# A change to a kernel

A Trainium2 kernel in Tile. Each change is traced through the code before it is run; then its result is given, and at the end why.

## The inputs

From the reference program:

~~~python
D_MODEL = 1024
BATCH = 1
SEQ = 512
DEPTH = 1
D_RNN = 1344
RNN_BLOCKS = 16
RNN_BLOCK_W = D_RNN // RNN_BLOCKS
RNN_CONV_W = 4
LRU_C = 8.0
N_HEADS = 16
N_KV = 4
HEAD_DIM = 64
GROUP = N_HEADS // N_KV
CMP_LEN = 32
CMP_STRIDE = 16
CMP_HIDDEN = 128
SEL_LEN = 64
N_SELECT = 16
WINDOW = 512
Q_BLOCK = 64
D_FF = 3 * D_MODEL
FFN_CONV_W = 3
EPS = 1e-6
NEG = -1e30
FORCE = 1e6
kernel_name = 'hybrid_rglru_nsa_convffn'
_drawn_inputs = setup_inputs
def setup_inputs(seed: int = 0) -> dict:
    key = jax.random.key(seed)
    k = jax.random.split(key, 28)
    def nrm(kk, shape, scale):
        return jax.random.normal(kk, shape, jnp.float32) * scale
    d, hd = D_MODEL, HEAD_DIM
    n_in = 2 * D_RNN + N_HEADS * hd + 6 * N_KV * hd + 3 * N_HEADS + 2 * d
    u = jax.random.uniform(k[9], (D_RNN,), jnp.float32, 0.9, 0.999)
    sg = u ** (1.0 / LRU_C)
    lam = jnp.log(sg) - jnp.log1p(-sg)
    return {
        'x': nrm(k[0], (BATCH, SEQ, d), 1.0),
        'norm1_g': 1.0 + nrm(k[1], (d,), 0.02),
        'w_in': nrm(k[2], (d, n_in), d ** -0.5),
        'rnn_conv_w': nrm(k[3], (RNN_CONV_W, D_RNN), RNN_CONV_W ** -0.5),
        'rnn_conv_b': nrm(k[4], (D_RNN,), 0.02),
        'rg_w_a': nrm(k[5], (RNN_BLOCKS, RNN_BLOCK_W, RNN_BLOCK_W), RNN_BLOCK_W ** -0.5),
        'rg_b_a': nrm(k[6], (D_RNN,), 0.02),
        'rg_w_x': nrm(k[7], (RNN_BLOCKS, RNN_BLOCK_W, RNN_BLOCK_W), RNN_BLOCK_W ** -0.5),
        'rg_b_x': nrm(k[8], (D_RNN,), 0.02),
        'lru_lambda': lam,
        'w_rnn_out': nrm(k[10], (D_RNN, d), D_RNN ** -0.5),
        'q_norm_g': 1.0 + nrm(k[11], (hd,), 0.02),
        'k_cmp_norm_g': 1.0 + nrm(k[12], (hd,), 0.02),
        'k_slc_norm_g': 1.0 + nrm(k[13], (hd,), 0.02),
        'k_win_norm_g': 1.0 + nrm(k[14], (hd,), 0.02),
        'cmp_pe_k': nrm(k[15], (CMP_LEN, hd), 0.1),
        'cmp_w1_k': nrm(k[16], (CMP_LEN * hd, CMP_HIDDEN), (CMP_LEN * hd) ** -0.5),
        'cmp_w2_k': nrm(k[17], (CMP_HIDDEN, hd), CMP_HIDDEN ** -0.5),
        'cmp_pe_v': nrm(k[18], (CMP_LEN, hd), 0.1),
        'cmp_w1_v': nrm(k[19], (CMP_LEN * hd, CMP_HIDDEN), (CMP_LEN * hd) ** -0.5),
        'cmp_w2_v': nrm(k[20], (CMP_HIDDEN, hd), CMP_HIDDEN ** -0.5),
        'w_attn_out': nrm(k[21], (N_HEADS * hd, d), (N_HEADS * hd) ** -0.5),
        'w_out': nrm(k[22], (d, d), d ** -0.5),
        'norm2_g': 1.0 + nrm(k[23], (d,), 0.02),
        'w_up': nrm(k[24], (d, 2 * D_FF), d ** -0.5),
        'ffn_conv_w': nrm(k[25], (FFN_CONV_W, 2 * D_FF), FFN_CONV_W ** -0.5),
        'ffn_conv_b': nrm(k[26], (2 * D_FF,), 0.02),
        'w_down': nrm(k[27], (D_FF, d), D_FF ** -0.5),
    }
def setup_inputs(seed=0):
    import zlib
    import numpy as np
    out = dict(_drawn_inputs(seed))
    spreads = {}
    factors = {'norm1_g': 6.662,
     'rg_b_a': 24.75,
     'rg_b_x': 8.0,
     'q_norm_g': 8.0,
     'k_cmp_norm_g': 50.155,
     'k_slc_norm_g': 8.0,
     'k_win_norm_g': 8.0,
     'cmp_pe_k': 8.0,
     'cmp_pe_v': 27.536,
     'norm2_g': 15.532,
     'ffn_conv_b': 15.375,
     'rnn_conv_b': 3.635}
    for name, (base, spread) in spreads.items():
        noise = np.random.default_rng([zlib.crc32(name.encode()), seed]).standard_normal(out[name].shape)
        drawn = base * np.exp(spread * noise) if base else spread * noise
        out[name] = jnp.asarray(drawn.astype(out[name].dtype))
    for name, factor in factors.items():
        out[name] = (out[name] * factor).astype(out[name].dtype)
    return out
~~~

## The kernel

This version passes the check below. Parts that the changes do not touch are left out, as marked.

~~~python
from contextlib import ExitStack, nullcontext
import numpy as np
import concourse.bass as bass
import concourse.tile as tile
from concourse import mybir
F32 = mybir.dt.float32
F32R = mybir.dt.float32r
I32 = mybir.dt.int32
AF = mybir.ActivationFunctionType
ALU = mybir.AluOpType
AX = mybir.AxisListType
PSUM = bass.MemoryType.PSUM
S = 512
D = 1024
D_RNN = 1344
D_FF = 3072
CH = 126
NCH = 11
NEG = -8e30
EPS = 1e-6
KO = D // 128
FC = D_FF // 128
P_G1, P_G2, P_KS, P_KW, P_KC, P_QG = 0, 8, 16, 17, 18, 19
P_CW, P_CB, P_BA, P_BX, P_LAM = 20, 64, 75, 86, 97
P_FW, P_FB = 108, 252
NP_ = 300
C_ID, C_ONE, C_MASK, C_CM, C_C01, C_BO, C_RM, C_HL = 0, 128, 256, 768, 896, 1024, 1026, 1030
NC_ = 1032
FILLS = [("q", 2), ("q", 3), ("qn", 1), ("k", 1), ("mga", 0), ("mga", 1), ("q", 4), ("q", 5), ("kf", 2), ("qn", 2),
         ("v", 1), ("mga", 2), ("q", 6), ("mga", 3), ("q", 7), ("qn", 3)]
FILLS += [("mga", 4), ("kf", 3)] + [("mga", c) for c in range(5, 8)] + [("mgr", c) for c in range(8)]
FILL_RATE = 1.8
PRO = 5
FILL_MORE = {(0, 0): 2, (0, 1): 1.5, (1, 5): 0.8, (4, 0): 0.8, (4, 1): 1.5, (4, 2): 1.2, (4, 3): 0.5, (7, 3): 1, (8, 0): 2, (12, 1): 2, (15, 1): 1}
FILL_CP = 1.2
LAG = 2
STEPS = (1, 1, 2, 2, 0, 0)
CMP_AT, CSTEP = 3, 4
MS_L0, MS_L, KL1, KL2, QN_L = 4, 3, 12, 14, 6
MS1, RT1, SQ_W = 3, 8, 4
VP0 = (2, 2)
HPRI = 200
WARM = 9
DVE_LO = (("q", 0), ("w1v", 0))
NPL = 6
DLAST = 2
SUM_AT, SUM_RATE = 20, ((43, 1.0), (66, 2.4), (82, 16.0), (116, 2.0), (999, 3.0))
WLEAD = 2
EARLY = "mmSSSmmSSmmm"
RNN_STEPS = ("rx0 rx1 rx2 rx3 rg0 rx4 rx5 rg1 scan0 rgate0 rgate1 rg2 rgate2 rgate3 rx6 gelu0 rx7 rgate4 rgate5 rg3 "
             "scan1 rx8 rx9 rgate6 rx10 rgate7 gelu1 rgate8 rg4 rg5 scan2 rgate9 gelu2")
RNN_STEPS = [(s.rstrip("0123456789"), int(s.lstrip("abcdefghijklmnopqrstuvwxyz"))) for s in RNN_STEPS.split()]
MERGE = ("roa0 roa1 roa2 rob0 a0 a1 roa3 b0 b1 roa4 rob1 a2 b2 roa5 a3 b3 roa6 rob2 a4 b4 a5 b5 roa7 rob3 "
# ... lines 54 to 78 left out
PLAN = weight_plan()
WIDX = {(n, c): i for i, (n, c, _) in enumerate(PLAN)}
def drain(g):
    while True:
        try:
            next(g)
        except StopIteration as e:
            return e.value
def rows(c):
    return min(CH, D_RNN - CH * c)
class Kern:
    def __init__(self, tc, nc, a, out):
        self.tc, self.nc, self.a, self.out = tc, nc, a, out
        self.wpos = 0
        self.wpri = 0
        self.pool_lo = False
        self.wready = {}
        self.sum_steps = self.sums()
        self.sum_at = SUM_AT
        self.sum_done = NPL - 1
        self.rp2 = None
    def wtiles(self, rp=None, one=True):
        one = one and rp is not None
        raw = (rp or self.wp).tile([128, 1024], F32, name="wraw", bufs=1 if one else 2)
        hi = self.wp.tile([128, 1024], F32R, name="whi", bufs=3)
        lo = self.wp.tile([128, 1024], F32R, name="wlo", bufs=3)
        return raw, hi, lo
    def _wprep(self, i, rp=None, pri=None):
        nc = self.nc
        name, c, n = PLAN[i]
        more = self.rp2 if rp is None and i % 2 else None
        if name == "w2":
            raw = self.ea.tile([128, n], F32, name="w2r")
            hi, lo = (self.wp.tile([128, 1024], F32R, name=t, bufs=3) for t in ("whi", "wlo"))
        else:
            raw, hi, lo = self.wtiles(rp or more, more is None)
        w = self.a["w"][i, :, :n]
        if name in ("u1", "u2", "u3"):
            while self.sum_done < c:
                next(self.sum_steps)
            s = lambda n: self.ws[c][32 * n:32 * n + 32].rearrange("r (p x) -> (r p) x", p=4)
            q = {"u1": ((0, 512, w[:, 0:512]), (512, 1024, s(3))),
                 "u2": ((0, 512, s(0)), (512, 1024, s(1))),
                 "u3": ((0, 512, s(2)), (512, 1024, w[:, 512:1024]))}[name]
        else:
            q = ((0, n, w),)
        for o, e, src in q:
            dma = nc.sync.dma_start(raw[:, o:e], src)
        while self.sum_at <= i:
            with self.tc.issue_after(dma.ins):
                next(self.sum_steps, None)
            self.sum_at += next(r for n, r in SUM_RATE if self.sum_at < n)
        with self.tc.high_priority(self.wpri if pri is None else pri):
            self.last_hi = nc.scalar.copy(hi[:, :n], raw[:, :n])
            if self.pool_lo and (name, c) not in DVE_LO:
                for o in range(0, n, 256):
                    e = slice(o, min(o + 256, n))
                    nc.gpsimd.tensor_sub(lo[:, e], raw[:, e], hi[:, e].bitcast(F32))
            else:
                e = 512 if name == "rob" else n
                nc.vector.tensor_sub(lo[:, :e], raw[:, :e], hi[:, :e].bitcast(F32))
        if name == "rob":
            r = rows(NCH - 1)
            b = lambda x: x[:r, 512:].rearrange("p (m b c) -> p m b c", m=2, b=2)[:, :, 1]
            with self.tc.high_priority(HPRI):
                nc.vector.tensor_sub(b(hi), b(raw), b(hi).bitcast(F32))
        if name == "rg" and n == 1024:
            x = hi[:, 512:]
            with self.tc.high_priority(HPRI):
                nc.scalar.activation(x, x.bitcast(F32), AF.Copy, scale=self.cc[:, C_HL:C_HL + 1])
                nc.vector.scalar_tensor_tensor(x, lo[:, 512:].bitcast(F32), self.cc[:, C_HL + 1:C_HL + 2],
                                               x.bitcast(F32), ALU.mult, ALU.add)
        self.wready[(name, c)] = (hi, lo)
    def w(self, name, c, ahead=1):
        i = WIDX[(name, c)]
        while self.wpos <= min(i + ahead, len(PLAN) - 1):
            self._wprep(self.wpos)
            self.wpos += 1
        return self.wready.pop((name, c))
    def mm3(self, ps, wt, cols, rhs, first, last, rows=128):
        nc = self.nc
        wh, wl = (w[:rows, cols] for w in wt)
        xh, xl = (x[:rows] for x in rhs)
        nc.tensor.matmul(ps, wh, xh, start=first, stop=False)
        nc.tensor.matmul(ps, wh, xl, start=False, stop=False)
        nc.tensor.matmul(ps, wl, xh, start=False, stop=last)
    def proj_g(self, name, c):
        wt = self.w(name, c)
        ps = self.mmps()
        for k in range(KO):
            self.mm3(ps, wt, slice(128 * k, 128 * k + 128), (self.xh[:, k], self.xl[:, k]), k == 0, k == KO - 1)
            yield
        return ps
    def mmps(self):
        if self.early is None:
            return self.ps.tile([128, S], F32, name="mm", bufs=self.mmb)
        tag = EARLY[self.early]
        self.early += 1
        return self.ps.tile([128, S], F32, name="em", tag={"m": "mm", "S": "S"}[tag], bufs={"m": 2, "S": 3}[tag])
    def proj(self, name, c):
        return drain(self.proj_g(name, c))
    def split(self, hi, lo, src):
        self.nc.scalar.copy(hi, src)
        self.nc.vector.tensor_sub(lo, src, hi.bitcast(F32))
    def rsqrt(self, y, m, t):
        v = self.nc.vector
        v.tensor_scalar(y.bitcast(I32), m.bitcast(I32), -0.5, 1597463007.0, op0=ALU.mult, op1=ALU.add)
        v.tensor_mul(t, y, y)
        v.tensor_mul(t, t, m)
        v.scalar_tensor_tensor(t, t, -10.0 / 3, t, ALU.add, ALU.mult)
        v.scalar_tensor_tensor(y, t, 5.0, y, ALU.add, ALU.mult)
        v.tensor_mul(t, y, y)
        v.scalar_tensor_tensor(t, t, -0.5 * (3.0 / 8) ** 3, m, ALU.mult, ALU.mult)
        v.scalar_tensor_tensor(y, t, 1.5 * 3.0 / 8, y, ALU.add, ALU.mult)
    def norm_in(self, k, x, gcol):
        nc = self.nc
        g = self.pp[:, gcol + k:gcol + k + 1]
        nc.scalar.activation(self.xh[:, k], x, AF.Copy, scale=g)
        return nc.vector.scalar_tensor_tensor(self.xl[:, k], x, g, self.xh[:, k].bitcast(F32), ALU.mult, ALU.subtract)
    def norm_sq(self, k, x, pool):
        nc = self.nc
        if k == 0:
            self.sqa = pool.tile([128, S], F32, name="sqa")
            nc.scalar.activation(self.sqa, x, AF.Square)
        else:
            sq = pool.tile([128, S], F32, name="sq", bufs=2)
            nc.scalar.activation(sq, x, AF.Square)
            nc.gpsimd.tensor_tensor(self.sqa, self.sqa, sq, ALU.add)
    def build(self):
        tc, nc, a = self.tc, self.nc, self.a
        tp = lambda name, **kw: tc.tile_pool(name=name, bufs=1, reuse_waits="tile", **kw)
        L = ExitStack()
        with L:
            L.enter_context(tp("rpad", side="right")).tile([128, 56], F32, name="rpad")
# ... lines 213 to 215 left out
            drp = self.drp = L.enter_context(tc.tile_pool(name="drp", bufs=1, space=bass.MemoryType.DRAM))
            self.mg = {}
            for n in ("mga", "mgr"):
                for c in range(8):
                    self.mg[n, c] = drp.tile([128, S], F32, name=f"{n}{c}")
            self.pp = self.cst.tile([128, NP_], F32, name="pp")
            self.cc = self.cst.tile([128, NC_], F32, name="cc")
            self.ones = self.cst.tile([128, 128], F32R, name="ones")
            self.rstd = self.cst.tile([128, S], F32, name="rstd")
            self.rstdt = self.cst.tile([128, 4], F32, name="rstdt")
            nc.scalar.dma_start(self.pp[:, P_G1:P_G1 + KO], a["pp"][:, P_G1:P_G1 + KO])
            self.ident = self.cc[:, C_ID:C_ID + 128]
            self.xh = xp.tile([128, KO, S], F32R, name="xh")
            self.xl = xp.tile([128, KO, S], F32R, name="xl")
            R2 = ExitStack()
            with R2:
                with tp("at") as self.at, ExitStack() as at_ps, tc.manual_schedule(engines={mybir.EngineType.PE}):
# ... lines 233 to 235 left out
                    with tp("ea1", side="right") as self.ea:
                        pss = self.norm1()
                    with tp("ea2", side="right") as self.ea:
                        self.before_heads(pss)
                    self.early = None
                    otp = R2.enter_context(tp("otp", side="right"))
                    self.ot = otp.tile([128, KO, S], F32, name="ot")
# ... lines 243 to 252 left out
                self.ma = mgp.tile([128, KO, S], F32, name="ma")
                PB = ExitStack()
# ... lines 255 to 258 left out
            with tp("hgp", side="right") as self.hgp:
                self.hgh, self.hgl = {}, {}
                self.wpri = HPRI
                with tp("rnn") as self.rn:
                    self.rnn()
                self.wpri = 0
                with tp("mrg") as self.mr:
                    self.mh = self.mr.tile([128, KO, S], F32R, name="mh")
                    self.ml = self.mr.tile([128, KO, S], F32R, name="ml")
                    self.merge()
                    self.xn = mgp.tile([128, KO, S], F32, name="xn", tag="ma")
# ... lines 270 to 273 left out
    def run(self, g):
        while True:
            try:
                next(g)
            except StopIteration as e:
                return e.value
            self.tick()
    def norm1(self):
# ... lines 282 to 285 left out
        x = at.tile([128, KO, S], F32, name="x")
        msp = self.ps.tile([128, S], F32, name="msp", tag="O", bufs=1)
        warm = self.ea.tile([128, S], F32R, name="warm")
        nc.vector.memset(warm.bitcast(F32), 0.0)
        wt = [self.wtiles(), self.wtiles()]
        n = 256
        c = [slice(n * j, n * j + n) for j in range(4)]
        for j in range(4):
            for i in range(2):
                nc.sync.dma_start(wt[i][0][:, c[j]], a["w"][i, :, c[j]])
                nc.sync.dma_start(x[:, 2 * j + i], a["x"][:, 2 * j + i])
        nc.sync.dma_start(self.pp[:, KO:], a["pp"][:, KO:])
        for _ in range(WARM):
            nc.tensor.matmul(msp, warm[:, 0:128], warm, start=True, stop=True)
        nc.vector.memset(self.ones.bitcast(F32), 1.0)
        pss = [self.mmps() for _ in range(2)]
        for j in range(4):
            for i in range(2):
                k = 2 * j + i
                raw, hi, lo = wt[i]
                self.split(hi[:, c[j]], lo[:, c[j]], raw[:, c[j]])
                xl = self.norm_in(k, x[:, k], P_G1)
                if i == 1:
                    for kk in (k - 1, k):
                        for ps, w in zip(pss, wt):
                            self.mm3(ps, w[1:], slice(128 * kk, 128 * kk + 128), (self.xh[:, kk], self.xl[:, kk]),
                                     kk == 0, kk == KO - 1)
                if k == KO - 1:
                    self._wprep(2, self.ea, 20)
                    nc.sync.dma_start(self.cc, a["cc"])
        self.wpos = 3
        sqa = at.tile([128, S], F32, name="sqa")
        for k in range(KO):
            if k == SQ_W:
                self._wprep(3)
                self.wpos = 4
            sq = sqa if k == 0 else at.tile([128, S], F32, name="sq", bufs=3)
            with self.tc.issue_after(self.last_hi.ins):
                nc.scalar.activation(sq, x[:, k], AF.Square)
            if k:
                with self.tc.issue_after(xl.ins):
                    nc.vector.tensor_tensor(sqa, sqa, sq, ALU.add)
        self.rstd2t = self.cst.tile([128, 4], F32, name="rstd2t")
        e = at.tile([128, 4, 128], F32, name="rse")
        def token_rstd():
            ms = msp[:, 0:8].rearrange("p (t c) -> p t c", t=4)
            for t in range(4):
                nc.tensor.matmul(ms[:, t], sqa[:, 128 * t:128 * t + 128], self.cc[:, C_ONE:C_ONE + 2],
                                 start=True, stop=True)
            m = at.tile([128, 4], F32, name="rsm")
            w = at.tile([128, 4], F32, name="rsw")
            with self.tc.high_priority(HPRI):
                nc.vector.tensor_scalar(m, ms[:, :, 0], 1.0 / D, EPS, op0=ALU.mult, op1=ALU.add)
                self.rsqrt(self.rstdt, m, w)
                nc.scalar.copy(e, self.rstdt.rearrange("p (t o) -> p t o", o=1).to_broadcast([128, 4, 128]))
            nc.vector.scalar_tensor_tensor(self.rstd2t, self.rstdt, 1.0 / 64, self.rstdt, ALU.mult, ALU.mult)
        def row_rstd():
            pt = self.ps.tile([128, S], F32, name="T", bufs=2)
            for t in range(4):
                nc.tensor.transpose(pt[:, 128 * t:128 * t + 128], e[:, t], self.ident)
            with self.tc.high_priority(HPRI):
                nc.scalar.copy(self.rstd, pt)
        self.later(KO + MS1, token_rstd)
        self.later(KO + RT1, row_rstd)
        for c in range(2):
            pss.append(self.run(self.proj_g("vc", c)))
        return pss
    def before_heads(self, pss):
        nc, at = self.nc, self.at
        self.gkq = self.cst.tile([128, 3], F32, name="gkq")
        nc.vector.tensor_scalar(self.gkq, self.pp[:, P_KS:P_KS + 3], self.pp[:, P_QG:P_QG + 1], None, op0=ALU.mult)
        self.G = at.tile([128, 4, 48], F32, name="G")
        self.kfull, self.kraw, self.qs, self.rq, self.V, self.qms = {}, {}, {}, {}, {}, {}
        self.compress_in("k", pss[:2])
        self.compress_in("v", pss[2:])
# ... lines 361 to 364 left out
        for g in range(2):
            for x in range(2):
                self.later(1, lambda g=g, x=x: self.k_fin(g, x))
        self.run(self.compress_hid("v"))
        self.run(self.q_proj(1))
        self.later(4, lambda: self.q_norm(0))
        v = self.v_pair0()
        c = self.compress_out()
# ... lines 373 to 377 left out
        self.run(v)
    def later(self, n, f, short=False):
        self.queue.append([n, f, short])
    def tick(self):
        for e in self.queue:
            e[0] -= 1
        self.due(0 if self.gather else len(self.queue))
    def due(self, n):
        while self.queue and self.queue[0][0] <= 0 and (n or not self.queue[0][2]):
            n -= self.queue[0][2]
            self.queue.pop(0)[1]()
    def short_ps(self, shape):
        tag, n = ("S", 3) if self.gather else ("T", 2)
        return self.ps.tile(shape, F32, name="sp", tag=tag, bufs=n)
# ... lines 392 to 395 left out
        def fill(n):
            due[0] += n
            while due[0] >= 1:
                due[0] -= 1
                next(fills, None)
                self.tick()
        S0 = self.scores(0)
        for _ in range(6):
# ... lines 404 to 412 left out
        def mid():
            self.due(1)
            next(cs, None)
# ... lines 416 to 433 left out
    def fills(self):
        nc = self.nc
        for kind, c in FILLS:
# ... lines 437 to 447 left out
            else:
                ps = yield from self.proj_g(kind, c)
                g = self.mgo.tile([128, S], F32, name="mgo", bufs=2)
                if kind == "mga":
                    nc.scalar.copy(g, ps)
                else:
                    nc.vector.tensor_mul(g, ps, self.rstd)
                nc.sync.dma_start(self.mg[kind, c], g)
    def compress_in(self, kind, pss):
        nc, at = self.nc, self.ea
        f = at.tile([128, 4, 8, 35], F32, name="cf", bufs=1)
        nc.sync.dma_start(f[:, :, :, 32:35], self.a["pe" + kind])
        for c in range(2):
            ps = pss[c]
            pv = ps.rearrange("p (q m s) -> p s m q", q=32, m=8, s=2)
            rv = self.rstd.rearrange("p (q m s) -> p s m q", q=32, m=8, s=2)
            for g in range(2):
                for par in range(2):
                    o = slice(64 * par, 64 * par + 64)
                    i = slice(64 * g, 64 * g + 64)
                    nc.vector.tensor_tensor(f[o, 2 * c + g, :, 0:32], pv[i, par], rv[i, par], ALU.mult)
        ch = at.tile([128, 2, 4, 8, 35], F32R, name="ch" + kind, tag="ch", bufs=2)
        flat = lambda t: t.rearrange("p g m q -> p (g m q)")
        setattr(self, "ch" + kind, ch)
        def rest():
            with nullcontext() if kind == "k" else self.tc.issue_after(self.last_sq.ins):
                nc.scalar.copy(flat(ch[:, 0]), flat(f))
            nc.vector.tensor_sub(flat(ch[:, 1]), flat(f), flat(ch[:, 0]).bitcast(F32))
        if kind == "k":
            rest()
        else:
            self.later(2 * KO + 1, rest)
    def compress_hid(self, kind):
        nc, at = self.nc, self.ea
        ch = getattr(self, "ch" + kind)
        ps = self.mmps()[:, 0:272].rearrange("p (s g i) -> p s g i", s=2, g=4)
        for m in range(16):
            if m % 8 == 0:
                wh, wl = self.w("w1" + kind, m // 8)
            col = slice(128 * (m % 8), 128 * (m % 8) + 128)
            q = m // 8
            nc.tensor.matmul(ps.rearrange("p s g i -> p (s g) i"), wh[:, col],
                             ch[:, :, :, m % 8, q:q + 34].rearrange("p s g i -> p (s g) i"),
                             start=(m == 0), stop=False)
            nc.tensor.matmul(ps[:, 0], wl[:, col], ch[:, 0, :, m % 8, q:q + 34],
                             start=False, stop=(m == 15))
            if m % 3 == 2:
                yield
        t = at.tile([128, 4, 34], F32, name="ct", bufs=2)
        nc.scalar.copy(t, ps[:, 1])
        nc.vector.tensor_add(t, t, ps[:, 0])
        b = at.tile([128, 1], F32, name="cb", bufs=2)
        nc.vector.tensor_copy(b, t[:, 0, 32:33])
        hid = at.tile([128, 4, 32], F32, name="hid" + kind)
        nc.scalar.activation(hid, t[:, :, 0:32], AF.Gelu_apprx_tanh, bias=b)
        if kind == "k":
            self.hk = at.tile([128, 2, 128], F32R, name="hk")
            self.split(self.hk[:, 0], self.hk[:, 1], hid.rearrange("p g i -> p (g i)"))
        else:
            self.hv = [at.tile([128, 4, 4, 32], F32R, name=n) for n in ("hv", "hvl")]
            h4 = hid.rearrange("p g (o i) -> p g o i", o=1).to_broadcast([128, 4, 4, 32])
            with self.tc.high_priority(HPRI):
                nc.scalar.copy(self.hv[0], h4)
                nc.vector.tensor_sub(self.hv[1], h4, self.hv[0].bitcast(F32))
    def compress_out(self):
# ... lines 513 to 515 left out
        ps = self.mmps()[:, 0:256].rearrange("p (g d) -> p g d", g=4)
# ... lines 517 to 522 left out
        self.vc2 = keep.tile([128, 2, 4, 64], F32R, name="vc2")
        self.split(self.vc2[:, 0], self.vc2[:, 1], ps)
        yield
        ps = self.mmps()[:, 0:128]
        self.mm3(ps, (w2h, w2l), slice(0, 128), (hk[:, 0], hk[:, 1]), True, True)
        kc = at.tile([128, 128], F32, name="kcn")
        k2 = at.tile([128, 128], F32, name="kc2")
        y = at.tile([128, 128], F32, name="kcy")
        t = at.tile([128, 128], F32, name="kct")
        nc.scalar.copy(kc, ps)
        nc.scalar.activation(k2, ps, AF.Square)
        self.kcs = keep.tile([128, 4, 2, 32], F32R, name="kcs")
        def rest():
            ms = self.ps.tile([128, 128], F32, name="T", bufs=2)
            nc.tensor.matmul(ms, self.cc[:, C_ONE:C_ONE + 128], k2, start=True, stop=True)
            nc.vector.tensor_scalar(k2, ms, 1.0 / 128, EPS, op0=ALU.mult, op1=ALU.add)
            self.rsqrt(y, k2, t)
            nc.vector.scalar_tensor_tensor(kc, kc, self.gkq[:, 2:3], y, ALU.mult, ALU.mult)
            kv = kc.rearrange("p (g i) -> p g i", g=4)
            self.split(self.kcs[:, :, 0], self.kcs[:, :, 1], kv)
        self.later(2, rest)
    def head_ms(self, ps, dst):
        nc, at = self.nc, self.at
        sq = at.tile([128, S], F32, name="hsq", tag="scr", bufs=2)
        with self.tc.high_priority(HPRI):
            self.last_sq = nc.scalar.activation(sq, ps, AF.Square)
        def rest():
            ms = self.short_ps([128, 4, 2])
            for t in range(4):
                nc.tensor.matmul(ms[:, t], sq[:, 128 * t:128 * t + 128], self.cc[:, C_BO:C_BO + 2], start=True, stop=True)
            nc.vector.tensor_copy(dst, ms)
        self.later(self.ms_l, rest, True)
    def head_rms(self, dst, msb, n, post):
        nc, at = self.nc, self.at
        bc = lambda t: t.rearrange("p (t o) -> p t o", o=1).to_broadcast([128, 4, n])
        y = at.tile([128, 4, n], F32, name="rmy", bufs=2)
        t = at.tile([128, 4, n], F32, name="rmt", bufs=2)
        nc.vector.tensor_tensor(msb, msb, bc(self.rstd2t), ALU.mult)
        nc.vector.tensor_scalar(msb, msb, EPS, None, op0=ALU.add)
        self.rsqrt(y, msb, t)
        nc.vector.scalar_tensor_tensor(dst, y, post, bc(self.rstdt), ALU.mult, ALU.mult)
    def k_pair(self, p):
        nc, at = self.nc, self.at
        raws = []
        msb = at.tile([128, 4, 4], F32, name="kms", bufs=2)
        for x, name in enumerate(("ks", "kw")):
            ps = yield from self.proj_g(name, p)
            raw = at.tile([128, S], F32, name="kraw", bufs=2)
            self.head_ms(ps, msb[:, :, 2 * x:2 * x + 2])
            nc.scalar.copy(raw, ps)
            raws.append(raw)
        rk = at.tile([128, 4, 4], F32, name="rk", bufs=2)
        def scale(x):
            pb = self.short_ps([128, S])
            for t in range(4):
                nc.tensor.transpose(pb[:, 128 * t:128 * t + 128], es[x][:, t].rearrange("p g o -> p (g o)"), self.ident)
            nc.vector.scalar_tensor_tensor(raws[x], raws[x], self.gkq[:, x:x + 1], pb, ALU.mult, ALU.mult)
        def chain():
            self.head_rms(rk, msb, 4, 1.0)
            expand(0)
        def expand(x):
            es[x] = at.tile([128, 4, 2, 64], F32, name="rke", tag="scr", bufs=2)
            for t in range(4):
                nc.scalar.copy(es[x][:, t], rk[:, t, 2 * x:2 * x + 2].rearrange("p (g o) -> p g o", o=1)
                                      .to_broadcast([128, 2, 64]))
        es = {}
        self.later(4, chain)
        self.later(KL1, lambda: scale(0), True)
        self.later(KL1, lambda: expand(1))
        self.later(KL2, lambda: scale(1), True)
        self.kraw[p] = raws
    def k_fin(self, g, x):
        nc, at = self.nc, self.at
        if x == 0:
            self.kfull[g] = tuple(at.tile([128, 2, S], F32R, name=n, bufs=2) for n in ("kh", "kl"))
# ... lines 598 to 600 left out
        o = slice(64 - i.start, 128 - i.start)
        with self.tc.issue_after(self.last_exp.ins) if g == 3 else nullcontext():
            nc.scalar.copy(kh[i, x], raw[i])
            nc.vector.tensor_sub(kl[i, x], raw[i], kh[i, x].bitcast(F32))
            nc.scalar.copy(kh[o, x], kh[i, x].bitcast(F32))
            nc.vector.tensor_copy(kl[o, x], kl[i, x].bitcast(F32))
    def q_proj(self, c):
        nc, at = self.nc, self.at
        ps = yield from self.proj_g("q", c)
        if c % 2 == 0:
            self.qms[c // 2] = at.tile([128, 4, 4], F32, name="qms", bufs=2)
        self.head_ms(ps, self.qms[c // 2][:, :, 2 * (c % 2):2 * (c % 2) + 2])
        for g in range(2):
            q = at.tile([128, S], F32R, name="qs", bufs=8)
            i = slice(64 * g, 64 * g + 64)
            o = slice(64 - 64 * g, 128 - 64 * g)
            nc.scalar.copy(q[i], ps[i])
            nc.vector.tensor_sub(q[o], ps[i], q[i].bitcast(F32))
            self.qs[2 * c + g] = q
    def q_norm(self, g):
        rq = self.at.tile([128, 4, 4], F32, name="rq", bufs=2)
        self.head_rms(rq, self.qms[g], 4, 0.125)
        self.rq[g] = rq
    def v_pair0(self):
        nc, at = self.nc, self.at
        n, kk = 304, 3
        pss = [self.ps.tile([128, n], F32, name="v0", tag=t, bufs=b) for t, b in (("S", 3), ("S", 3), ("O", 1), ("S", 3))]
        for k in range(KO):
            if k % kk == 0:
                wh, wl = self.w("v0", k // kk)
            col = slice(n * (k % kk), n * (k % kk) + n)
            for ts in ((range(4),) if k % kk == 0 else (range(2), range(2, 4))):
                for x, w in ((self.xh, wh), (self.xl, wh), (self.xh, wl)):
                    for t in ts:
                        nc.tensor.matmul(pss[t], x[:, k, 128 * t:128 * t + 128], w[:, col], start=(k == 0 and x is self.xh and w is wh),
                                         stop=(k == KO - 1 and w is wl))
                yield
# ... lines 638 to 648 left out
    def v_split(self, p, t, ps):
        nc = self.nc
        rs = self.rstdt[:, t:t + 1]
        v = self.at.tile([128, 4, 128], F32R, name="v", bufs=8)
        pv = ps[:, 0:256].rearrange("p (a d) -> p a d", a=4)
        nc.scalar.activation(v[:, :, 0:64], pv, AF.Copy, scale=rs)
        nc.vector.scalar_tensor_tensor(v[:, :, 64:128], pv, rs, v[:, :, 0:64].bitcast(F32), ALU.mult, ALU.subtract)
        self.V[(p, t)] = v
    def v_pair(self, p):
        nc, at = self.nc, self.at
        n, kk = 256, 4
        ws = [self.w(f"v{p}", j, ahead=0) for j in range(2)]
        for t in range(4):
            ps = self.ps.tile([128, n], F32, name="mm", bufs=self.mmb)
# ... lines 663 to 672 left out
    def cmp_scores(self, g):
        nc, at = self.nc, self.at
        s = self.hd.tile([128, 4, 4, 32], F32, name="cs", bufs=1)
        lo = self.hd.tile([128, 4, 4, 32], F32, name="cl", bufs=1)
        for r2 in range(2):
            ps = self.ps.tile([128, 2, 4, 64], F32, name="S", bufs=3)
# ... lines 679 to 690 left out
        m = self.hd.tile([128, 16], F32, name="cmx", bufs=2)
        nc.vector.tensor_reduce(m, s3, axis=AX.X, op=ALU.max)
        b16 = lambda t: t.rearrange("p (a o) -> p a o", o=1).to_broadcast([128, 16, 32])
        rqt = self.hd.tile([128, 4, 4], F32, name="rqt", bufs=2)
# ... lines 695 to 698 left out
        sm = self.hd.tile([128, 16], F32, name="csm", bufs=2)
# ... lines 700 to 704 left out
        p = self.hd.tile([128, 4, 4, 32], F32, name="cl", bufs=1)
# ... lines 706 to 708 left out
    def cmp_probs(self, g):
        nc, at = self.nc, self.at
        p = self.cp
        T = self.ps.tile([128, S], F32, name="T", bufs=2)
        for t in range(4):
            nc.tensor.transpose(T[:, 128 * t:128 * t + 128], p[:, t].rearrange("p r i -> p (r i)"), self.ident)
        self.pc = [self.hd.tile([128, S], F32R, name=f"cp{r}", bufs=1) for r in range(2)]
# ... lines 716 to 721 left out
        self.vcp = self.hd.tile([128, 2, 128], F32R, name="vcp", bufs=1)
# ... lines 723 to 725 left out
    def scores(self, h):
# ... lines 727 to 732 left out
        mx = self.hd.tile([128, 2, 4], F32, name="mx", bufs=2)
        sm = self.hd.tile([128, 2, 4], F32, name="sm", bufs=2)
        bs = self.hd.tile([128, 2, 4], F32, name="bs", bufs=2)
        s = {}
        for i, xs in ((0, (0, 1)), (1, (0, 1)), (2, (0,)), (3, (0,)), (2, (1,)), (3, (1,))):
# ... lines 738 to 740 left out
            ps = self.ps.tile([128, len(xs), n], F32, name="S", bufs=3)
            nc.tensor.matmul(ps, qt, kh[:, xs[0]:xs[-1] + 1, 0:n], start=True, stop=False)
            nc.tensor.matmul(ps, qt, kl[:, xs[0]:xs[-1] + 1, 0:n], start=False, stop=True)
            for x in xs:
                s[i, x] = self.hd.tile([128, n], F32, name=f"s{i}", bufs=4)
# ... lines 746 to 760 left out
    def attend(self, h, s, mid):
        nc, at = self.nc, self.at
        g, p = h // 4, h // 8
        if h == 0:
            self.hd.tile([128, 48], F32, name="hpad")
        O = self.ps.tile([128, S], F32, name="O", bufs=1)
        first = [True]
        def pv(lhsT, rhs, q0, last=False):
            for n, r in enumerate(rhs):
                nc.tensor.matmul(O[:, q0:S], lhsT, r, start=first[0], stop=(last and n == len(rhs) - 1))
                first[0] = False
        pend = []
        for bank in ([(0, 0)], [(0, 1), (0, 3)], [(1, 1), (1, 3)], [(1, 0)], [(0, 2), (1, 2)]):
            T = self.ps.tile([128, S], F32, name="T", bufs=2)
# ... lines 775 to 779 left out
            th = self.hd.tile([128, S], F32R, name="pth", bufs=5)
            tl = self.hd.tile([128, S], F32R, name="ptl", bufs=5)
# ... lines 782 to 803 left out
        t = at.tile([128, S], F32, name="olo", tag="scr", bufs=2)
        nc.scalar.copy(t[0:64], O[64:128])
        nc.vector.tensor_tensor(self.ot[o, h // 2], O[0:64], t[0:64], ALU.add)
    def out_split(self, otl):
        self.oh = otl.tile([128, KO, S], F32R, name="oh")
        self.ol = otl.tile([128, KO, S], F32R, name="ol")
        for k in range(KO):
            self.split(self.oh[:, k], self.ol[:, k], self.ot[:, k])
    def renorm(self, k):
        nc = self.nc
        x = self.xr.tile([128, S], F32, name="xr", bufs=2)
        nc.sync.dma_start(x, self.a["x"][:, k])
        nc.vector.tensor_mul(x, x, self.rstd)
        self.norm_in(k, x, P_G1)
    def attn_out(self):
# ... lines 819 to 824 left out
        for m in range(8):
            wt = self.w("ao", m)
            ps = self.ps.tile([128, S], F32, name="mm", bufs=self.mmb)
# ... lines 828 to 833 left out
            if m == 3:
                with self.tc.issue_after(ins):
                    self.c8 = self.lru_c8()
                    self.npw = self.cst.tile([128, 3 * FC + 8], F32, name="npw")
# ... lines 838 to 841 left out
    def tab(self, *args, **kw):
        with self.tc.issue_after(self.last_tab.ins):
            self.last_tab = self.nc.scalar.activation(*args, **kw)
    def lru_exp(self):
        lam = self.pp[:, P_LAM:P_LAM + NCH]
        self.lt = self.cst.tile([128, NCH], F32, name="lt")
        self.ly = self.cst.tile([128, NCH], F32, name="ly")
        self.nc.vector.tensor_scalar(self.lt, lam, -1.0, None, op0=ALU.mult)
        self.nc.vector.tensor_tensor(self.lt, self.lt, lam, ALU.max)
        self.tab(self.ly, self.lt, AF.Exp, scale=-1.0)
    def lru_c8(self):
        nc = self.nc
        lam = self.pp[:, P_LAM:P_LAM + NCH]
        c8 = self.cst.tile([128, NCH], F32, name="c8")
        t, y = self.lt, self.ly
        s = self.cst.tile([128, NCH], F32, name="ls")
# ... lines 858 to 871 left out
    def rnn(self):
# ... lines 873 to 876 left out
        gs = {NCH - 1: self.hgp.tile([128, S], F32, name="g", tag=f"l{NCH - 1}")}
        def rx(c):
            ps = self.proj("rx", c)
            u = rn.tile([128, S + 32], F32, name="u", bufs=2)[:, 0:S + 3]
# ... lines 881 to 884 left out
            xc = rn.tile([128, S], F32, name="xc", bufs=6)
# ... lines 886 to 888 left out
            xch = rn.tile([128, S], F32R, name="xch", bufs=5)
            xcl = rn.tile([128, S], F32R, name="xcl", bufs=5)
            self.split(xch, xcl, xc)
            if (c ^ 1) < NCH:
                st[c ^ 1] = rn.tile([128, S], F32R, name="st", bufs=4)
# ... lines 894 to 897 left out
        def gates(t, xs):
# ... lines 899 to 902 left out
            for o in range(n)[::-1]:
                for gi in range(2):
                    pss[o, gi] = self.ps.tile([128, S], F32, name="mm", bufs=self.mmb)
                    b = gi * n + o
                    self.mm3(pss[o, gi], wt, slice(128 * b, 128 * b + 128), xs[o][1:], True, n == 1, rows(2 * t + o))
            for o in range(n)[::-1]:
# ... lines 909 to 914 left out
                r = rn.tile([128, S], F32, name="r", bufs=6)
                iv = self.hgp.tile([128, S], F32, name="iv", tag=f"h{c}")
# ... lines 917 to 921 left out
        def scan(batch):
            av = {}
            for c, r, iv in batch:
                av[c] = rn.tile([128, S], F32, name="a", bufs=4)
                self.tab(av[c], r, AF.Exp, scale=c8[:, c:c + 1])
                self.tab(r, r, AF.Tanh, scale=c8[:, c:c + 1])
                tm = rn.tile([128, S], F32, name="tm", bufs=2)
# ... lines 929 to 935 left out
        def rgate(c):
            ps = self.proj("rgate", c)
            gs[c] = self.hgp.tile([128, S], F32, name="g", tag=f"l{c}")
            if c < 8:
                self.last_g = nc.scalar.copy(gs[c], ps)
            else:
                with self.tc.high_priority(HPRI):
                    self.last_g = nc.vector.tensor_copy(gs[c], ps)
            o = 64 + 2 * c
            nc.gpsimd.dma_start(gs[NCH - 1][o:o + 2], gs[c][126:])
        def gelu(cs):
            for c in cs:
                n = rows(c)
                self.tab(gs[c][:n], gs[c][:n], AF.Gelu_apprx_tanh)
                hg = rn.tile([128, S], F32, name="hg", bufs=2)
                nc.vector.tensor_mul(hg[:n], gs[c][:n], hc[c][:n])
                self.hgh[c] = self.hgp.tile([128, S], F32R, name="hgh", tag=f"h{c}")
                self.hgl[c] = self.hgp.tile([128, S], F32R, name="hgl", tag=f"l{c}")
                self.split(self.hgh[c][:n], self.hgl[c][:n], hg[:n])
                if c == NCH - 1:
                    self.hgb = self.hgp.tile([128, S], F32R, name="hgb")
# ... lines 957 to 972 left out
    def merge(self):
        nc, mr = self.nc, self.mr
        sg, ps = {}, {}
        def part(m, w, cs):
            for i, c in enumerate(cs):
                self.mm3(ps[m], w, slice(128 * i, 128 * i + 128), (self.hgh[c], self.hgl[c]), c == 0, False, CH)
        def early(m):
            sg[m] = mr.tile([128, S], F32, name="sg", bufs=5)
            nc.sync.dma_start(sg[m], self.mg["mgr", m])
            w = self.w("roa", m)
            self.tab(sg[m], sg[m], AF.Sigmoid)
            ps[m] = self.ps.tile([128, S], F32, name="mm", bufs=self.mmb)
            part(m, w, range(8))
# ... lines 986 to 1003 left out
    def w_out(self):
        nc, mr = self.nc, self.mr
        for m in range(8):
            wt = self.w("wo", m)
            ps = self.ps.tile([128, S], F32, name="mm", bufs=self.mmb)
            for k in range(KO):
                self.mm3(ps, wt, slice(128 * k, 128 * k + 128), (self.mh[:, k], self.ml[:, k]), k == 0, k == KO - 1)
            xr = mr.tile([128, S], F32, name="xr", bufs=2)
# ... lines 1012 to 1020 left out
        ps = [self.proj("up", 0)]
        ms = self.ps.tile([128, S], F32, name="misc")[:, 0:8].rearrange("p (t c) -> p t c", t=4)
# ... lines 1023 to 1025 left out
        small = lambda n: mr.tile([128, 4], F32, name=n)
        m, y, w = small("rsm"), small("rsy"), small("rsw")
        e = mr.tile([128, 4, 128], F32, name="rse")
# ... lines 1029 to 1033 left out
        with self.tc.high_priority(HPRI):
            pt = self.ps.tile([128, S], F32, name="mm", bufs=self.mmb)
# ... lines 1036 to 1040 left out
    def sums(self):
        nc, a = self.nc, self.a
        self.ws = {}
        def first(j, h):
            if h == 0:
                self.ws[j] = self.drp.tile([128, 2048], F32, name=f"ws{j}")
            o = slice(64 * h, 64 * h + 64)
            nc.sync.dma_start(self.ws[j][o], a["wi"][j, o])
        def add(j, o, src):
            nc.gpsimd.dma_start(self.ws[j][o], src, accum_op=ALU.add, max_dma_last_dim=8192)
# ... lines 1051 to 1064 left out
    def ffn(self):
# ... lines 1066 to 1068 left out
        f = [ff.tile([128, 8, S], F32, name="f0")]
        fs = lambda j: f[j // 8][:, j % 8]
        npw = self.npw
        def conv(src, c, neg=False):
            tap = lambda j: npw[:, j * FC + c - FC:j * FC + c - FC + 1] if neg else pc(P_FW, j * nu + c)
            y = ff.tile([128, S], F32, name="y", bufs=4)
            nc.scalar.activation(y, src, AF.Identity, bias=pc(P_FB, c), scale=tap(2))
            for j in (1, 0):
                n = 2 - j
                nc.vector.scalar_tensor_tensor(y[:, n:], src[:, 0:S - n], tap(j), y[:, n:], ALU.mult, ALU.add)
            return y
        def plain(c):
            ps = self.up0.pop(0) if self.up0 else self.proj("up", c)
            nc.vector.tensor_mul(ps, ps, self.rstd)
            return conv(ps, c)
        def gated(j, yg, yv):
            nc.gpsimd.tensor_mul(fs(j), yg, yv)
        SB = {}
        ff.tile([128, 8], F32, name="opad")
        def op(name, src):
            SB[name] = [ff.tile([128, 4, 256], F32R, name=name + h) for h in ("h", "l")]
            self.split(*SB[name], src)
        def prep(x, tmp):
# ... lines 1092 to 1097 left out
            t = lambda: tmp.tile([128, 4, 256], F32, name="t", bufs=3)
# ... lines 1099 to 1119 left out
        def prod(ps, w, o, name, start=False):
            for k in range(4):
                c = slice(o + 128 * k, o + 128 * k + 128)
                xh, xl = (x[:, k] for x in SB[name])
                nc.tensor.matmul(ps, w[0][:, c], xh, start=start and k == 0, stop=False, skip_group_check=True)
                nc.tensor.matmul(ps, w[0][:, c], xl, start=False, stop=False, skip_group_check=True)
                nc.tensor.matmul(ps, w[1][:, c], xh, start=False, stop=(k == 3), skip_group_check=True)
        def seed(j):
            r0 = self.ps.tile([128, S], F32, name="mm", bufs=self.mmb)
            r1 = self.ps.tile([128, S], F32, name="mm", bufs=self.mmb)
# ... lines 1130 to 1136 left out
            with self.tc.high_priority(HPRI):
                ad = ff.tile([128, S], F32, name="ad", bufs=2)
                ac = ff.tile([128, 256], F32, name="ac", bufs=2)
# ... lines 1140 to 1145 left out
        def rest(j, r0, r1):
            w = self.w("u3", j, WLEAD)
            prod(r0[:, 256:512], w, 0, "b22")
            prod(r0[:, 0:256], w, 512, "b21")
            w = self.w("u4", j, WLEAD)
            prod(r1[:, 0:256], w, 0, "t4")
            yg = conv(r0, j)
            nc.scalar.activation(yg, yg, AF.Gelu_apprx_tanh)
            gated(j, yg, conv(r1, FC + j, True))
        with self.tc.tile_pool(name="xt", bufs=1, reuse_waits="tile") as xt:
            x = xt.tile([128, KO, S], F32, name="xs")
# ... lines 1157 to 1165 left out
        f += [self.xp.tile([128, 8, S], F32, name="f" + t, tag=t) for t in ("xh", "xl")]
        ff.tile([128, 56], F32, name="fpad")
        with self.tc.tile_pool(name="fd", bufs=1, reuse_waits="tile") as fd:
# ... lines 1169 to 1175 left out
    def down(self, fd, fs):
        nc = self.nc
        ps = [self.ps.tile([128, S], F32, name="mm", bufs=self.mmb) for _ in range(7)]
        ps.append(self.ps.tile([128, S], F32, name="misc"))
        ops = {}
        def get(k):
            w = self.w("dn", k, 2 if k < 2 else 1)
            h, l = (fd.tile([128, S], F32R, name=n, bufs=4) for n in ("fh", "fl"))
            nc.scalar.copy(h, fs(k))
            with self.tc.issue_after(self.last_sum.ins):
                nc.vector.tensor_sub(l, fs(k), h.bitcast(F32))
            ops[k] = (w, (h, l))
        def mm(m, k, c=slice(0, S)):
            w, x = ops[k]
            self.mm3(ps[m][:, c], w, slice(128 * m, 128 * m + 128), [t[:, c] for t in x], k == 0, k == FC - 1 and c.stop == S)
        get(0)
        get(1)
        for ms in (range(0, 4), range(4, 8)):
# ... lines 1194 to 1202 left out
        for m in range(8):
            o = self.ff.tile([128, S], F32, name="y", bufs=4)
# ... lines 1205 to 1211 left out
def lay_out(i):
# ... lines 1213 to 1220 left out
    def kmaj(w):
        return w.reshape(-1, 128, w.shape[1]).transpose(1, 0, 2)
# ... lines 1223 to 1226 left out
    def gate_block(w, co, ci):
        z = np.zeros((128, 128), f)
        for n in range(16):
            a0, a1 = max(84 * n, chans[ci].start), min(84 * n + 84, chans[ci].stop)
            b0, b1 = max(84 * n, chans[co].start), min(84 * n + 84, chans[co].stop)
            if a0 < a1 and b0 < b1:
                z[a0 - chans[ci].start:a1 - chans[ci].start, b0 - chans[co].start:b1 - chans[co].start] = \
                    w[n, a0 - 84 * n:a1 - 84 * n, b0 - 84 * n:b1 - 84 * n]
        return z
    def up(c):
        return kmaj(np.asarray(i["w_up"])[:, 128 * c:128 * c + 128])
    W = np.zeros((len(PLAN), 128, 1024), f)
# ... lines 1239 to 1301 left out
    pp = np.zeros((128, NP_), f)
    pp[:, P_G1:P_G1 + 8] = np.asarray(i["norm1_g"]).reshape(8, 128).T
    pp[:, P_G2:P_G2 + 8] = np.asarray(i["norm2_g"]).reshape(8, 128).T
    for col, n in ((P_KS, "k_slc_norm_g"), (P_KW, "k_win_norm_g"), (P_KC, "k_cmp_norm_g"), (P_QG, "q_norm_g")):
        pp[:, col] = np.tile(np.asarray(i[n]), 2)
# ... lines 1307 to 1333 left out
    def pe_pad(pe):
        p = np.asarray(pe).reshape(2, 8, 2, 64).transpose(2, 3, 1, 0).reshape(128, 1, 8, 2)
        z = np.zeros((128, 4, 8, 3), f)
        z[..., :2] = p
        return z
# ... lines 1339 to 1342 left out
def kernel(**inputs):
# ... lines 1344 to 1347 left out
    aps = {k: nc.dram_tensor("in_" + k, v.shape, mybir.dt.from_np(v.dtype), kind="ExternalInput").ap()
           for k, v in arrays.items()}
    out = nc.dram_tensor("out_0", (128, KO, S), F32, kind="ExternalOutput").ap()
# ... lines 1351 to 1356 left out
~~~

## The check

Each version is built for the chip and then run in the instruction-level simulator with its race detector on. The run must end, and the outputs must be finite and agree with the reference within bounds. A version can fail by a data race, a semaphore race, a deadlock, NaN or inf, wrong values, a read of memory that it has not written, or a refusal by the build. The simulator fills memory that was never written with NaN and refuses most reads of bytes that still belong to an earlier tile. Tile gives a tile its slot at its first write; tiles of one tag take their slots in the order in which the code first writes them, while other ready work may be reordered; a deadlock over slots is found when the kernel is built.

## Change 1, to the kernel above

~~~diff
--- before.py
+++ after.py
@@ -37,10 +37,9 @@
 STEPS = (1, 1, 2, 2, 0, 0)
 CMP_AT, CSTEP = 3, 4
 MS_L0, MS_L, KL1, KL2, QN_L = 4, 3, 12, 14, 6
-MS1, RT1, SQ_W = 3, 8, 4
+MS1, RT1, SQ_W = 3, 9, 4
 VP0 = (2, 2)
 HPRI = 200
-WARM = 9
 DVE_LO = (("q", 0), ("w1v", 0))
 NPL = 6
 DLAST = 2
@@ -223,7 +222,7 @@
             self.ones = self.cst.tile([128, 128], F32R, name="ones")
             self.rstd = self.cst.tile([128, S], F32, name="rstd")
             self.rstdt = self.cst.tile([128, 4], F32, name="rstdt")
-            nc.scalar.dma_start(self.pp[:, P_G1:P_G1 + KO], a["pp"][:, P_G1:P_G1 + KO])
+            nc.scalar.dma_start(self.pp, a["pp"])
             self.ident = self.cc[:, C_ID:C_ID + 128]
             self.xh = xp.tile([128, KO, S], F32R, name="xh")
             self.xl = xp.tile([128, KO, S], F32R, name="xl")
@@ -294,8 +293,7 @@
             for i in range(2):
                 nc.sync.dma_start(wt[i][0][:, c[j]], a["w"][i, :, c[j]])
                 nc.sync.dma_start(x[:, 2 * j + i], a["x"][:, 2 * j + i])
-        nc.sync.dma_start(self.pp[:, KO:], a["pp"][:, KO:])
-        for _ in range(WARM):
+        for _ in range(10):
             nc.tensor.matmul(msp, warm[:, 0:128], warm, start=True, stop=True)
         nc.vector.memset(self.ones.bitcast(F32), 1.0)
         pss = [self.mmps() for _ in range(2)]
@@ -307,9 +305,11 @@
                 xl = self.norm_in(k, x[:, k], P_G1)
                 if i == 1:
                     for kk in (k - 1, k):
-                        for ps, w in zip(pss, wt):
-                            self.mm3(ps, w[1:], slice(128 * kk, 128 * kk + 128), (self.xh[:, kk], self.xl[:, kk]),
-                                     kk == 0, kk == KO - 1)
+                        o = slice(128 * kk, 128 * kk + 128)
+                        for n, (x2, y) in enumerate(((1, self.xh), (1, self.xl), (2, self.xh))):
+                            for ps, w in zip(pss, wt):
+                                nc.tensor.matmul(ps, w[x2][:, o], y[:, kk], start=(kk + n == 0),
+                                                 stop=(kk == KO - 1 and n == 2))
                 if k == KO - 1:
                     self._wprep(2, self.ea, 20)
                     nc.sync.dma_start(self.cc, a["cc"])
@@ -499,7 +499,8 @@
         b = at.tile([128, 1], F32, name="cb", bufs=2)
         nc.vector.tensor_copy(b, t[:, 0, 32:33])
         hid = at.tile([128, 4, 32], F32, name="hid" + kind)
-        nc.scalar.activation(hid, t[:, :, 0:32], AF.Gelu_apprx_tanh, bias=b)
+        with self.tc.issue_after(self.last_rke.ins) if kind == "k" else nullcontext():
+            nc.scalar.activation(hid, t[:, :, 0:32], AF.Gelu_apprx_tanh, bias=b)
         if kind == "k":
             self.hk = at.tile([128, 2, 128], F32R, name="hk")
             self.split(self.hk[:, 0], self.hk[:, 1], hid.rearrange("p g i -> p (g i)"))
@@ -550,7 +551,8 @@
             ms = self.short_ps([128, 4, 2])
             for t in range(4):
                 nc.tensor.matmul(ms[:, t], sq[:, 128 * t:128 * t + 128], self.cc[:, C_BO:C_BO + 2], start=True, stop=True)
-            nc.vector.tensor_copy(dst, ms)
+            with self.tc.high_priority(HPRI):
+                nc.vector.tensor_copy(dst, ms)
         self.later(self.ms_l, rest, True)
     def head_rms(self, dst, msb, n, post):
         nc, at = self.nc, self.at
@@ -582,9 +584,8 @@
             expand(0)
         def expand(x):
             es[x] = at.tile([128, 4, 2, 64], F32, name="rke", tag="scr", bufs=2)
-            for t in range(4):
-                nc.scalar.copy(es[x][:, t], rk[:, t, 2 * x:2 * x + 2].rearrange("p (g o) -> p g o", o=1)
-                                      .to_broadcast([128, 2, 64]))
+            self.last_rke = nc.scalar.copy(es[x], rk[:, :, 2 * x:2 * x + 2].rearrange("p t (g o) -> p t g o", o=1)
+                                           .to_broadcast([128, 4, 2, 64]))
         es = {}
         self.later(4, chain)
         self.later(KL1, lambda: scale(0), True)
~~~

### Trace

1. The hunks, in order.
 - Constants: `RT1` goes from 8 to 9 (delay of `row_rstd` in the queue); `WARM` is removed.
 - `build`: one DMA on the scalar queue loads all of `self.pp` [128, 300], where before it loaded 8 columns.
 - `norm1`: the sync DMA for columns 8 onward goes; the warm-up count becomes a literal 10, all into `msp` (tag `O`).
 - `norm1`: the first two projections' matmuls are reordered over two PSUM tiles `pss`, new names `o`, `x2`, `y` appear, and `n` is bound again.
 - `compress_hid`: the gelu for "k" is put in `issue_after(self.last_rke.ins)`.
 - `head_ms`: the copy out of `ms` gets high priority.
 - `k_pair.expand`: four scalar copies become one, saved as `self.last_rke`; tile `rke`, tag `scr`, 2 slots.

2. `RT1`. `norm1` ends with `self.later(KO + MS1, token_rstd)`, `self.later(KO + RT1, row_rstd)`, then `for c in range(2): pss.append(self.run(self.proj_g("vc", c)))`. KO is 1024 // 128 = 8, so the counts are 11 and now 17 (16 before). Does `row_rstd` still run inside `norm1`?
 `run` does `next(g)` and, when it did not stop, `self.tick()`. `proj_g` yields once per k in `range(KO)`, so 8 times. The ninth `next` raises StopIteration and returns with no tick. One projection gives 8 ticks, two give 16.
 - Tick 1: the counts become 10 and 16.
 - Tick 8 (end of c = 0): 3 and 9.
 - Tick 11: token is 0, and `due` pops it. The row entry is 6.
 - Tick 16 (last of c = 1): row is 17 - 16 = 1. `due` tests `self.queue[0][0] <= 0`, and 1 fails.
 With the old value the entry reached exactly 0 at tick 16 and ran there, which agrees with the passing kernel. Now `norm1` returns with `row_rstd` still queued.

3. Does anything else tick between `norm1` and the first reader? `w` calls `_wprep`, which may do `next(self.sum_steps)`; neither printed body calls `tick`. The queue entries are counted only from their own `later` call, so the left-out opening lines of `norm1` cannot shorten them. After `norm1` comes `self.before_heads(pss)`. Its printed opening makes `gkq`, `G` and empty dicts, then calls `self.compress_in("k", pss[:2])` directly. There is no `run` or `tick` there. The left-out lines of `before_heads` come after both `compress_in` calls.

4. What does `compress_in` read? It builds `rv = self.rstd.rearrange(...)` at once and executes `nc.vector.tensor_tensor(f[o, 2 * c + g, :, 0:32], pv[i, par], rv[i, par], ALU.mult)` in its body. Only `rest` can be deferred. First trip: c = 0, g = 0, par = 0 reads partitions 0 to 63 of `rstd`. Middle trip: c = 1, g = 0, par = 0 reads the same half. Last trip: c = 1, g = 1, par = 1 reads partitions 64 to 127. Together the trips read all 128 partitions of `rstd`.
 Who writes `rstd` before? `self.rstd = self.cst.tile([128, S], F32, name="rstd")` only names it. The printed writer is `nc.scalar.copy(self.rstd, pt)` inside `row_rstd`. `token_rstd` writes `rstdt`, `e` and `rstd2t`, which are other tiles. So the multiplies are traced before the only printed writer.

5. Could scheduling rescue it? Dependencies are recorded in the order in which the code issues instructions. A read traced before the write gets no read-after-write edge on it; the later write would be ordered behind that read. High priority on the `rstd` copy cannot turn this around. A tile also gets its slot at its first write, and here eight reads for "k" and eight for "v" come before any write. The next tick happens only when a later generator is run. This is a read of never-written memory on every schedule.

6. The `pp` load. `a["pp"]` is a [128, 300] array by `pp = np.zeros((128, NP_), f)`, and `self.pp` has the same shape, so the shapes agree. It is traced before every reader: `norm_in` reads columns 0 to 7, `gkq` reads 16 to 19. Removing the sync DMA takes away no other write. Tile supplies the semaphore wait. Closed by `nc.scalar.dma_start(self.pp, a["pp"])`.

7. Warm-up. The ten matmuls have `start=True, stop=True` into `msp`; nothing reads that result, and `token_rstd` starts afresh in columns 0 to 7. `warm` is filled by the memset before. No other printed line names `WARM`.

8. Reordered matmuls. `wt[i]` is (raw, hi, lo), so index 1 is hi and index 2 is lo. The products are hi·xh, hi·xl, lo·xh, as in `mm3`.
 - kk = 0, n = 0: start is true for both tiles, each its first matmul.
 - kk = 1, n = 0: the sum is 1, so no start.
 - kk = 3, n = 1: neither start nor stop.
 - kk = 7, n = 2: stop for both.
 The two groups are interleaved. Would one start clear the other's bits? The Trainium skill's PSUM page says a first matmul clears its own 2 KiB bank over the written quadrants. Each `pss` tile is [128, 512] fp32, exactly one bank, so they are separate. Does the new `n` damage `n = 256`? The list `c` is already built before the loop, and the loop uses only `c[j]`. `x2` leaves `x` intact, and `o` and `y` are not reused.

9. `expand`. Output is [128, 4, 2, 64]; input `rk[:, :, 2x:2x+2]` is [128, 4, 2], broadcast to [128, 4, 2, 64]. For x = 0 that takes columns 0 and 1, for x = 1 columns 2 and 3, as the four copies did. It is SBUF to SBUF on ScalarE, and `scale(x)` reads `es[x][:, t]` of the same tile.

10. `last_rke`. Is it set before `compress_hid("k")` reaches its gelu? The call sites of `k_pair(0)` and `compress_hid("k")` are in left-out lines of `before_heads`. `compress_hid` yields at m = 2, 5, 8, 11, 14, five ticks, and `chain` is due after 4, so a `k_pair` run just before would suffice. The order itself is not printed, so this stays open. The edge, when it exists, ties the gelu to an instruction already traced, so with the edges of traced order alone it closes no cycle.

11. `head_ms` priority. The copy still depends on the four matmuls into `ms`; priority affects only choice among ready work. Order of first writes within the tag stays that of the code.

12. Ranking. The reads of `rstd` in `compress_in("k")` come first in the code and are certain: 17 ticks are asked and 16 are given. The unresolved `last_rke` question comes later. The reordered matmuls, `pp` and `expand` hold up. The forecast is a read of memory that was never written, with a refusal or stop at build time as a less likely form of the same fault.

Verdict before the run: it reads memory that it has not written, or goes out of bounds (chance of passing: 4 in 100).

### Result

The version read memory that it had not written, or went out of bounds.

~~~text
RuntimeError: Attempt to read data for sbuf tensor rstd_89 (id: 9) accessed memory that's uninitialized
~~~

## Trying a fix

Steps 2 to 5 of the trace found this fault: `rstd_89` in the message is the tile `self.rstd`, whose one printed writer is due at 8 + 9 = 17 ticks where `norm1` gives 16. `RT1` at 8 is the largest value that fits, so only that number is the fault.

~~~diff
--- before.py
+++ after.py
@@ -38,5 +38,5 @@
 CMP_AT, CSTEP = 3, 4
 MS_L0, MS_L, KL1, KL2, QN_L = 4, 3, 12, 14, 6
-MS1, RT1, SQ_W = 3, 9, 4
+MS1, RT1, SQ_W = 3, 8, 4
 VP0 = (2, 2)
 HPRI = 200
~~~

With `RT1` at 8 the entry reaches 0 at tick 16, so `row_rstd` writes all of `rstd` before `compress_in` reads it, as in the passing kernel. The rest of the change stays. The remaining risk is `self.last_rke`, whose assignment before the gelu of "k" rests on left-out call sites, and the wider `issue_after` edge there. The other hunks held in the trace, so a pass is likely. Chance of passing: 88 in 100.

The patched version passed the check.

The pass confirms that the delay alone caused this stop, and that the `last_rke` hunk builds in place; the patched version was not run on a chip. It cures the fault: the write of `rstd` is again traced before its readers. It gives up one part of the change, the later `row_rstd`. Taking one off the count in `self.later(KO + RT1, row_rstd)` would serve equally. No run tested any one of the other hunks alone.

## Why change 1 failed

A read is made to wait for a write only when the code issued that write earlier, so a deferred write must come due before the first direct reader is traced. Before the change, the `row_rstd` entry came due on the last tick of `norm1`, with nothing to spare.

A chip would be harmed too, by the code's order: the multiplies would scale the compression inputs by whatever bytes lay in the tile. That was not run.

The trace in hindsight. The forecast was right, and steps 2 to 5 decided it. Step 10 rested on left-out call sites and stayed open ("so this stays open"). The patched version keeps that hunk and passed, so `last_rke` is set in time. The other hunks, which steps 6 to 9 and 11 closed, also stand in the patched version. Step 12's alternative of a stop at build time did not occur.

To carry over. When a change raises the delay of a deferred write in a tick queue, takes away ticks before it or moves a reader earlier, count the ticks delivered before the first direct reader of that tile. In this `run`, the `next` that ends a generator gives no tick.
